# A change to a kernel

A Trainium2 kernel in raw Bass. Each change is traced through the code before it is run; then its result is given, and at the end why.

## The inputs

From the reference program:

~~~python
D_MODEL = 1024
BATCH = 1
SEQ = 512
DEPTH = 2
BRANCH_WIDTH = D_MODEL // 2
N_BRANCH = 3
POOL_WINDOWS = (2, 4, 8, 16)
POOL_GROUPS = len(POOL_WINDOWS)
POOL_WIDTH = BRANCH_WIDTH
POOL_GROUP_DIM = POOL_WIDTH // POOL_GROUPS
DA_HEAD_DIM = 64
DA_WIDTH = BRANCH_WIDTH
DA_HEADS = DA_WIDTH // (2 * DA_HEAD_DIM)
Q_BLOCK = 128
REL_BUCKETS = 32
REL_MAX_DIST = 128
RW_WIDTH = BRANCH_WIDTH
RW_HEAD_DIM = 64
RW_HEADS = RW_WIDTH // RW_HEAD_DIM
DECAY_RANK = 64
ICLR_RANK = 64
GATE_RANK = 128
RW_LOW = 2 * DECAY_RANK + 2 * ICLR_RANK + GATE_RANK
RW_SHIFT_WIDTH = 3 * RW_WIDTH + RW_LOW
RW_SPLITS = [RW_WIDTH, 2 * RW_WIDTH, 3 * RW_WIDTH,
             3 * RW_WIDTH + 2 * DECAY_RANK, 3 * RW_WIDTH + 2 * DECAY_RANK + 2 * ICLR_RANK]
GN_EPS = 64e-5
IN_SPLITS = [POOL_WIDTH, POOL_WIDTH + DA_WIDTH, POOL_WIDTH + 2 * DA_WIDTH,
             POOL_WIDTH + 3 * DA_WIDTH, POOL_WIDTH + 3 * DA_WIDTH + RW_SHIFT_WIDTH]
D_FF = 4 * D_MODEL
LN_EPS = 1e-5
CHUNK = 64
def setup_inputs(seed=0):
    out = dict(first_inputs(seed))
    for name, value in second_inputs(seed + 1).items():
        if name != "x":
            out[name + "_2"] = value
    return out
def setup_inputs(seed=0):
    import zlib
    import numpy as np
    out = dict(_drawn_inputs(seed))
    spreads = {}
    factors = {'ln0_b': 3.257,
     'pool_scale': 7.962,
     'da_lambda': 3.238,
     'da_subln_g': 8.0,
     'rw_w2': 8.0,
     'rw_a0': 8.0,
     'rw_a2': 2.734,
     'rw_k_k': 8.0,
     'rw_k_a': 8.0,
     'rw_r_k': 2.992,
     'rw_gn_g': 8.0,
     'rw_gn_b': 8.0,
     'b_gate': 8.0,
     'ln1_b': 3.347,
     'ln2_b': 3.345,
     'g_mix_2': 8.0,
     'b_in_2': 6.667,
     'qn_a_2': 8.0,
     'kn_a_2': 8.0,
     'qn_b_2': 8.0,
     'kn_b_2': 8.0,
     'rel_bias_2': 8.0,
     'g_ffn_2': 6.36}
    for name, (base, spread) in spreads.items():
        noise = np.random.default_rng([zlib.crc32(name.encode()), seed]).standard_normal(out[name].shape)
        drawn = base * np.exp(spread * noise) if base else spread * noise
        out[name] = jnp.asarray(drawn.astype(out[name].dtype))
    for name, factor in factors.items():
        out[name] = (out[name] * factor).astype(out[name].dtype)
    return out
~~~

## The kernel

This version passes the check below. Parts that the changes do not touch are left out, as marked.

~~~python
from contextlib import ExitStack
import math
import numpy as np
import concourse.bass as bass
from concourse import mybir
F32 = mybir.dt.float32
I32 = mybir.dt.int32
F32R = mybir.dt.float32r
ALU = mybir.AluOpType
ACT = mybir.ActivationFunctionType
AX = mybir.AxisListType
P = 128
S = 512
D = 1024
L = 2
TT = S // P
DT = D // P
RING = 2
UNIT = 4096
MODS = 6 * DT
MOD_SLOTS = 4
EARLY_GATES = 6
ALPHA = (2.0 * L) ** 0.25
LN_EPS = 1e-5
KAPPA = math.exp(-0.5)
GN_EPS = 64e-5
ROOT_GUESS = float(0x5f3759df)
POOL_WINDOWS = (2, 4, 8, 16)
PAD = 8
DH = 4
CH = 64
NC = S // CH
PAIRS = 4
GROUPS = 2 * PAIRS
AHEAD = 3
NSMALL = 1160
LEVELS = (2, 4, 8, 16, 32)
OFFSET = 12
AHEAD_BEATS = 7
UP_PIECE = 75
GU_PIECE = 56
HEAD = 4
ZT = 15
Z_ORDER = (4, 5, 6, 7, 12, 13, 14, 0, 1, 2, 3, 8, 9, 10, 11)
BIAS1 = S + 3 * P
FT1 = 32
FT2 = 22
TOPK = 128
TOP_STEPS = TOPK // 8 + 2
TOP_EARLY = 4
HQ = 8
NEG = -1.0e30
TAKEN = -3.0e38
EPS2 = 1e-6
INDEX_SCALE = (64 ** -0.5) * (8 ** -0.5)
UNITS1 = 35
UNITS2 = 31
X_LO = 27504
W_HI = X_LO + 4096
ARENA = W_HI + 4096 + 1000
UNITS = L * (UNITS1 + UNITS2)
def columns(spec):
    at, out = 0, {}
    for name, n in spec:
        out[name] = (at, at + n)
        at += n
    return out, at
CONST, NCONST = columns([
    ("ident", 128), ("ident2", 64), ("ones_head", 128), ("headsum", 2), ("expand", 512),
    ("gram0", 256), ("gram1", 256), ("first_L", 128), ("level0", 320), ("level1", 320),
    ("keep", 512), ("edge", 64), ("freq", 8)])
PACK1, NPACK1 = columns([
    ("w2", 512), ("a2", 512), ("g2", 512), ("lam", 256), ("lam_init", 1), ("lam_out", 1),
    ("pool_scale", 4), ("b_gate", 24), ("mu_prev", 15), ("mu_next", 15), ("w0", 8), ("a0", 8),
    ("k_k", 4), ("k_a", 4), ("r_k", 4), ("gn_g", 4), ("gn_b", 4), ("subln", 1),
    ("pool_w", 512)])
PACK2, NPACK2 = columns([
    ("b_rows", 2760), ("qn_a", 64), ("kn_a", 64), ("qn_b", 1), ("kn_b", 1), ("b_mod", 48), ("g_mix", 8), ("g_ffn", 8),
    ("b_gates", 16)])
def constants():
    c = np.zeros((P, NCONST), np.float32)
    def put(name, a):
        c[:a.shape[0], CONST[name][0]:CONST[name][0] + a.shape[1]] = a
    t = np.arange(CH)
    put("ident", np.eye(P))
    put("ident2", np.vstack([np.eye(CH)] * 2))
    put("ones_head", np.kron(np.eye(2), np.ones((CH, CH))))
    put("headsum", np.kron(np.eye(2), np.ones((CH, 1))))
    put("expand", np.kron(np.eye(8), np.ones((1, CH))))
    s_, t_ = t[:, None], t[None, :]
    for d, (strict, within) in enumerate([(s_ < t_, s_ <= t_), (s_ > t_, s_ >= t_)]):
        put(f"gram{d}", np.vstack([np.hstack([strict, within, strict, within])] * 2))
    low = lambda m: (t[:, None] // m == t[None, :] // m + 1) & (t[:, None] // (2 * m) == t[None, :] // (2 * m))
    one = np.eye(CH, dtype=bool)
    put("first_L", np.vstack([np.hstack([low(1) | one, low(1).T | one])] * 2))
    put("level0", np.vstack([np.hstack([low(m) | one for m in LEVELS])] * 2))
    put("level1", np.vstack([np.hstack([low(m).T | one for m in LEVELS])] * 2))
    put("keep", np.ones((P, 1)) * (np.arange(S) % CH != 0))
    edges = []
    for side in (np.arange(PAD), np.arange(S - PAD, S)):
        for w in POOL_WINDOWS:
            hi, lo = np.minimum(side + w - w // 2, S), np.maximum(side - w // 2, 0)
            edges.append(1.0 / (hi - lo))
    put("edge", np.ones((P, 1)) * np.concatenate(edges)[None])
    theta = np.float32(500000.0) ** (-np.arange(0, 16, 2, dtype=np.float32) / np.float32(16))
    put("freq", np.ones((P, 1)) * theta[None].astype(np.float32))
    return c
def rel_buckets():
    rel = np.arange(-(S - 1), S)
    n = np.abs(rel)
    starts = [8, 12, 16, 23, 32, 46, 64, 91]
    large = 7 + sum((n >= s).astype(int) for s in starts)
    return np.where(rel > 0, 16, 0) + np.where(n < 8, n, np.minimum(large, 15))
def beats_of(g):
    j, d = g // 2, g % 2
    b0, b1 = ((0, 1), (2, 3))[d]
    turned = [("v_rows", j, (6,))] if d == 0 else []
    out = [[("prep", g, (b0, b1))], [], [("prep_w", g, ())], [], [("prep_a", g, ())], [], [("prep_b", g, ()), ("prep_ar", g, ())],
           [("gram", g, 0, (b0, b1))], [("gram", g, 1, (b0, b1)), ("unit", g, ())], [("turned", g, 0, (6,))] + turned,
           [("x0", g, (b0,)), ("turned", g, 1, (b1,))], [("turned", g, 2, (6,))]]
    for n in range(len(LEVELS)):
        last = n == len(LEVELS) - 1
        banks_a, banks_x, banks_t = (b0,), (b0,) if n else (6,), (b0,) if n == 0 or last else (6,)
        out += [[("inv_a", g, n, banks_a)] + ([("r0", g, (6,))] if last else []),
                ([] if last else [("inv_x", g, n, banks_x)]) + [("inv_t", g, n, banks_t)]]
    out += [[("wu", g, (b0, b1))], [("mq", g, (b0, b1))], [("oo", g, ())]]
    out += [[("link", g, i, (4 + i % 2,) if i < NC - 1 else ())] for i in range(NC)]
    if g == GROUPS - 1:
        out[-2].append(("ring_back", ()))
    if d:
        out[-1].append(("y_out", j, (7,)))
    return out
def steps_first(layer):
    out = []
    def add(name, *args, banks=()):
        out.append((name, args, banks))
    flip = 0
    add("pack_load")
    if layer == 0:
        for tt in range(2):
            add("norm_h1", 2, tt, banks=("power",))
        for tt in range(2):
            add("norm_b", 2, tt)
            add("norm_h1", 2, tt + 2, banks=("power",))
            add("turn", 2, tt, banks=(0, 4))
            add("split", tt)
        add("late_loads")
        add("z_half", 0)
        for tt in range(2, TT):
            add("norm_b", 2, tt)
        add("split", 2)
        add("split", 3)
        add("turn", 2, 2, banks=(0, 4))
        add("z_half", 1)
        add("turn", 2, 3, banks=(0, 4))
        add("z_half", 2)
        add("z_half", 3)
    else:
        for i in range(HEAD):
            add("z_half", i)
    def project_one(name, i):
        nonlocal flip
        add(name, i, banks=((1, 5, 2, 6)[i] if i < HEAD else flip % 2,))
        flip += 1
    def project(name, n):
        for i in range(n):
            project_one(name, i)
    add("params")
    add("opened")
    for i in range(ZT):
        project_one("z", i)
        if i == 4:
            add("keys")
        if i in (5, 6, 7):
            add("kk_part", i - 5)
        if i == 8:
            add("kk_sum", banks=(2, "power"))
        if i == 7:
            add("low")
        if i == 10:
            add("kk_turn", banks=(3,))
        if i in (11, 12):
            for j in (2 * i - 22, 2 * i - 21):
                add("kk_scale", j, banks=(2 + j % 2,))
        if i == 11:
            add("prep", 0, banks=(4, 7))
        if i == 12:
            add("prep_w", 0)
            add("prep_a", 0)
        if i == 13:
            add("prep_b", 0)
            add("prep_ar", 0)
    late = {}
    for g in range(GROUPS):
        for n, beat in enumerate(beats_of(g)):
            if g or n >= AHEAD_BEATS:
                late.setdefault(OFFSET * g + n - AHEAD_BEATS, []).append(beat)
    for n in sorted(late):
        for beat in late[n]:
            for part in beat:
                add(*part[:-1], banks=part[-1])
    for j in range(PAIRS):
        add("gn_mean", j, banks=(j % 2,))
    add("gn", banks=(0,))
    behind = {("u", 1): [("gn_turn",)], ("u", 2): [("gn_out", 0)], ("u", 3): [("gn_out", 1)], ("q", 1): [("gn_out", 2)],
              ("q", 3): [("gn_out", 3)],
              ("k", 0): [("pool_mix", 0)], ("k", 1): [("pool_mix", 1), ("pool_lo", 0)],
              ("k", 2): [("pool_mix", 2), ("pool_lo", 1)], ("k", 3): [("pool_mix", 3), ("pool_lo", 2)]}
    for name in "uqk":
        for i in range(4):
            add(name, i, banks=(4 + i % 2,))
            for late_, *at_ in behind.get((name, i), []):
                add(late_, *at_, banks={"gn_turn": (1,), "gn_out": (0, 1, 2), "pool_mix": (sum(at_) % 2,)}.get(late_, ()))
    add("pool_lo", 3)
    add("v_open", banks=(2, 3, 4, 5))
    for i in range(4):
        add("v", i)
    for tt in range(TT):
        add("v_out", tt)
    add("att_qk", 0, banks=(2, 3))
    for n in range(DH * TT + 3):
        if n + 1 < DH * TT:
            add("att_qk", n + 1, banks=((2, 3), (4, 5))[(n + 1) % 2])
        if n < DH * TT:
            add("att_soft", n)
        if 2 <= n < DH * TT + 2:
            add("att_tr", n - 2, banks=((6, 0)[n % 2],))
        if n >= 3:
            add("att_pv", n - 3, banks=((7, 1)[n % 2],))
    add("att_norm", banks=("power",))
    for n in range(3):
        for dt in range(DT):
            add("gate", n, dt, banks=(2 + dt % 2,))
            for h in range(DH if (n, dt) == (0, 1) else 0):
                add("att_out", h, banks=(h % 2,))
            if n == 2 and dt in (2, 3, 4, 5):
                add("yc_split", dt - 2)
        for dt in range(DT):
            add("branch", n, dt, banks=(4 + dt % 2,))
            if n == 2 and dt:
                add("merge_split", dt - 1)
    add("merge_split", DT - 1)
    out_steps(add)
    for tt in range(TT):
        add("norm_h0", 0, tt)
    for tt in range(TT):
        add("out_tile", tt)
        if tt == TT - 1:
            add("up_half", 0)
        add("norm_h1", 0, tt, banks=("power",))
        if tt:
            add("turn", 0, tt - 1, banks=(0, 1))
        add("norm_b", 0, tt)
    for i in range(1, HEAD):
        if i == HEAD - 1:
            add("turn", 0, 3, banks=(0, 1))
        add("up_half", i)
    add("mod_open")
    chunk = 0
    for i in range(FT1):
        if i == 8 and layer == 0:
            add("setup")
        add("up", i, banks=(2 + i % (HEAD if i < HEAD else 2),))
        while i >= 2 and chunk < min(MODS, MODS * (i - 1) // (FT1 - 6)):
            add("mod", chunk)
            chunk += 1
        if FT1 - AHEAD - 1 <= i < FT1 - 1:
            add("hid_split", i - (FT1 - AHEAD - 1))
    add("next", 0)
    down_steps(add, FT1)
    for tt in range(TT):
        last = tt == TT - 1
        add("down_last", tt)
        if tt >= 2 and layer == 0:
            add("turn", 1, tt - 2, banks=(0, 4))
        if last and layer == 0:
            add("norm_b", 1, tt - 1)
            add("next", 4)
        if last:
            add("down_rest", tt)
        add("norm_h0", 1, tt)
        add("norm_h1", 1, tt, banks=("power",))
        if layer and tt:
            add("next", (3, 5, 8)[tt - 1])
        if last and layer == 0:
            add("next", 5)
            add("turn", 1, 2, banks=(0, 4))
            add("next", 6)
        if layer or tt != TT - 2:
            add("norm_b", 1, tt)
            add("next", ((2, 3, None, 7), (2, 4, 6, 9))[layer][tt])
    if layer == 0:
        add("turn", 1, 3, banks=(0, 4))
    out = with_splits(out, first_pieces(), {ZT: ("u", 0), UP_PIECE + HEAD: ("turn", 0, 3)},
                      {UP_PIECE + i: (("norm_h1", 0, 2), ("out_tile", 3), ("turn", 0, 2), ("turn", 0, 2))[i] for i in range(HEAD)}, HEAD)
    return number(out)
def apart(k, steps):
    early = [[("pack_load", ())], [("params", ())], [("split", (p,)) for p in range(AHEAD)], []] if k else []
    if 0 < k < L:
        half = [("z_half", (i,)) for i in range(HEAD)]
        early[2:] = [[("split", (0,))], [("split", (1,)), ("split", (2,))], [("split", (3,))], half[:1], half[1:3], half[3:]]
    if k >= L:
        def of(*what):
            names = {"split": lambda n: ("split", (n,)), "qa": lambda n: ("qa_tile", (n,)), "out": lambda n: ("rows_out", ("qa", n))}
            return [names.get(name, lambda n: (name, (0, n)))(n) for name, n in what]
        opened = [("rows_open", ("qa",))]
        if k == L:
            early[2:] = [of(("split", 0)), of(("square", 0), ("rms", 0)), of(("scaled", 0), ("split", 1), ("split", 2)),
                         of(("square", 1), ("rms", 1), ("turn2", 0), ("low2", 0)), of(("scaled", 1), ("split", 3)), [],
                         opened + of(("turn2", 1), ("square", 2), ("rms", 2), ("low2", 1), ("qa", 0)),
                         of(("scaled", 2), ("turn2", 2), ("low2", 2), ("qa", 1), ("square", 3), ("rms", 3), ("scaled", 3), ("out", 0),
                            ("split", 4), ("split", 5), ("turn2", 3), ("low2", 3), ("split", 6), ("qa", 2), ("out", 1), ("qa", 3),
                            ("out", 2))]
        else:
            early[2:] = [[], of(("square", 0), ("rms", 0)), of(("scaled", 0)), of(("square", 1), ("rms", 1)),
                         of(("split", 0), ("scaled", 1), ("square", 2), ("split", 1)), of(("turn2", 0)),
                         opened + of(("split", 2), ("split", 3), ("turn2", 1)),
                         of(("rms", 2), ("low2", 0), ("square", 3), ("low2", 1), ("rms", 3), ("scaled", 2), ("qa", 0), ("turn2", 2),
                            ("low2", 2), ("scaled", 3), ("qa", 1), ("out", 0), ("split", 4), ("split", 5), ("turn2", 3), ("low2", 3),
                            ("split", 6), ("qa", 2), ("out", 1), ("qa", 3), ("out", 2))]
    return early, [s_ for s_ in steps if s_ not in sum(early, [])]
def totals(steps, uses):
    times, banks = {}, [0] * 8
    for name, args in steps:
        times[name] = times.get(name, 0) + 1
    for which in uses.values():
        for b in which[0]:
            if b != "power":
                banks[b] += 1
    return times, banks, sum("power" in which[0] for which in uses.values())
def out_steps(add):
    add("out_open", 0, banks=(0, 1, 2, 3))
    for i in range(4):
        add("out", 0, i)
    add("out_open", 1, banks=(4, 5, 6, 7))
def down_steps(add, tiles):
    add("down_open", banks=tuple(range(8)))
    for m in range(tiles):
        if m == tiles // 2:
            add("next", 1)
        if m + AHEAD < tiles:
            add("hid_split", m + AHEAD)
        if m < (tiles - 1) // 4 * 4:
            add("down", m)
def tile_pieces(name, unit, n, args=()):
    return [((name, *args, i), unit + i // 4, DT, (0, DT), (i % 4 * P, i % 4 * P + P), ((name, *args, i), 0)) for i in range(n)]
def row_pieces(name, unit, args=(), width=512):
    return [((name, *args, i), unit, DT, (2 * i, 2 * i + 2), (0, width), None if i < 3 else ((name + "_open", *args), TT - 1))
            for i in range(4)]
def branch_pieces(n, unit):
    return [(("branch", n, 2 * j), unit, 4, (0, 4), (256 * j, 256 * j + 256), (("branch", n, 2 * j + 1), 0)) for j in range(4)]
def down_pieces(unit, tiles):
    last = (tiles - 1) // 4 * 4
    return [(("down", m) if m < last else ("down_last", 0), unit + m // 4, 4, (m % 4, m % 4 + 1), (0, D), None)
            for m in range(tiles)]
def first_pieces():
    out = tile_pieces("z", 0, ZT) + tile_pieces("u", 4, 4) + tile_pieces("q", 5, 4) + tile_pieces("k", 6, 4) + row_pieces("v", 7)
    for n in range(3):
        out += tile_pieces("gate", 8 + 3 * n, DT, (n,)) + branch_pieces(n, 10 + 3 * n)
    out += row_pieces("out", 17, (0,)) + tile_row_pieces(18)
    assert len(out) == UP_PIECE
    return out + tile_pieces("up", 19, FT1) + down_pieces(27, FT1)
def tile_row_pieces(unit):
    return [(("out_tile", 0), unit, DT, (2 * i, 2 * i + 2), (0, 512), (("out_open", 1), TT - 1)) for i in range(4)]
def with_splits(steps, pieces, floors, heads, placed=0):
    at = {(name,) + args: n for n, (name, args, _) in enumerate(steps)}
    first = [at[piece[0]] for piece in pieces]
    before, floor = {}, 0
    if ("split", placed - 1) not in at:
        steps = [("split", (p,), ()) for p in range(placed)] + steps
        at = {(name,) + args: n for n, (name, args, _) in enumerate(steps)}
        first = [at[piece[0]] for piece in pieces]
    for p in range(placed, len(pieces)):
        floor = max(floor, at[floors[p]] if p in floors else 0)
        here = at[heads[p]] if p in heads else max(floor, first[max(p - AHEAD, 0)])
        before.setdefault(here, []).append(("split", (p,), ()))
    return [x for n, step in enumerate(steps) for x in before.get(n, []) + [step]]
def number(steps):
    used, out, uses_of = {}, [], {}
    for name, args, banks in steps:
        uses = []
        for b in banks:
            uses.append(used.get(b, 0))
            used[b] = used.get(b, 0) + 1
        out.append((name, args))
        uses_of[(name,) + args] = (banks, uses)
    return out, uses_of
def steps_second():
    out = []
    def add(name, *args, banks=()):
        out.append((name, args, banks))
    def rows_of(name):
        add("rows_open", name, banks=(4, 5, 6, 7))
        for i in range(4):
            add("rows", name, i)
        for tt in range(TT):
            add("rows_out", name, tt)
# ... lines 398 to 407 left out
    def turns_of(name, n, banks=(2, 3)):
        for c in range(n):
            add("rows_T", name, c, banks=(banks[c % len(banks)],))
    rest = [(name, i, tt) for name in ("qb", "kb", "vb") for i in range(4) for tt in range(TT)]
    def more(n):
        for name, i, tt in rest[:n]:
            if (i, tt) == (0, 0):
                add("rows_open", name, banks=(4, 5, 6, 7))
            add(*(("rows", name, i) if tt == 0 else ("rows_more", name, i, tt)))
            if i == 3:
                add("rows_out", name, tt)
            if (i, tt) == (3, TT - 1):
                add("bias", name)
        del rest[:n]
# ... lines 422 to 562 left out
def build(nc, stream, x_in, consts, pack1, ln_rows, edge1, pack2, edge2, pos, c_in, ada, out):
    ctx = ExitStack()
    def sbuf(name, cols, dt=F32, rows=P):
        return ctx.enter_context(nc.sbuf_tensor(name, [rows, cols], dt))
    def placed(name, cols):
        at = -(-nc.sbuf_base // 32) * 32
        return sbuf(name, cols), at
    def float32r_over(name, at, start, cols):
        return nc.alloc_sbuf_tensor_at(name, [P, cols], F32R, offset=at + 4 * start)
# ... lines 572 to 579 left out
    arena, arena_at = placed("arena", ARENA)
    banks_all = ctx.enter_context(nc.psum_tensor("banks", [P, 8 * 512], F32))
    bank = [banks_all[:, 512 * b:512 * b + 512] for b in range(8)]
    def across(b):
        return banks_all[:, 512 * b + 256:512 * b + 768]
    def C(name, rows=P, first=0):
        a, b = CONST[name]
        return const[first:first + rows, a:b]
    def rows_tiles(t):
        return t[:, :].rearrange("p (k s) -> p k s", k=DT)
# ... lines 590 to 592 left out
    def tiny(n):
        small_at[0] += n
        assert small_at[0] <= NSMALL
        return small[:, small_at[0] - n:small_at[0]]
    def sem(name):
        return ctx.enter_context(nc.semaphore(name))
# ... lines 599 to 615 left out
    def unit_of(ring_, n, k):
        s_ = n % RING
        return ring_[:, s_ * UNIT:(s_ + 1) * UNIT].rearrange("p (k c) -> p k c", k=k)
# ... lines 619 to 628 left out
    def pair_product(out_, left, right, start, stop):
        first = nc.tensor.matmul(out_, left[1], right[0], start=start, stop=False)
        low = nc.tensor.matmul(out_, left[0], right[1], start=False, stop=False)
        return first, low, nc.tensor.matmul(out_, left[0], right[0], start=False, stop=stop)
# ... lines 633 to 637 left out
        def __init__(self, eng, before):
            self.eng, self.before = eng, before
        def wait_ge(self, s_, value):
            value += self.before.get(s_.name, 0)
            if value > 0:
                self.eng.wait_ge(s_, value)
        def drain(self):
            return self.eng.drain()
        def dma_start(self, *args, **kw):
            return self.eng.dma_start(*args, **kw)
    class Feed:
        def __init__(self, base, pieces, hid_, tiles, pairs, heads):
            self.base, self.pieces, self.hid, self.tiles, self.pairs = base, pieces, hid_, tiles, pairs
            self.heads = {first + i: (memory, i) for first, memory in heads.items() for i in range(HEAD)}
            self.at = {}
            for p, piece in enumerate(pieces):
                self.at.setdefault(piece[0], p)
            self.down = len(pieces) - tiles
            self.counted = {}
            for p, piece in enumerate(pieces):
                if piece[5] is None:
                    self.counted[p] = len(self.counted) + 1
        def unit(self, p):
            return self.pieces[p][1]
        def raw(self, p, memory=ring):
            _, unit, k, (r0, r1), (c0, c1), _ = self.pieces[p]
            return unit_of(memory, self.base + unit, k)[:, r0:r1, c0:c1]
        def wait_loaded(self, eng, unit):
            eng.wait_ge(slot_loaded[(self.base + unit) % RING], 16 * ((self.base + unit) // RING + 1))
        def hi(self, p):
            _, _, _, (r0, r1), (c0, c1), _ = self.pieces[p]
            memory, at_ = self.heads.get(p, (hi_ring, p % 4))
            a = memory[:, at_ * 1024:at_ * 1024 + (r1 - r0) * (c1 - c0)]
            return a.rearrange("p (k c) -> p k c", k=r1 - r0)
        def held_before(self, p):
            if p in self.heads:
                return None
            p -= 4
            p -= 4 if p in self.heads else 0
            return p if p >= 0 else None
        def weights(self, p):
            return self.hi(p), self.raw(p, ring_r)
        def hid_pair(self, m):
            a = self.pairs[:, (m % 4) * 1024:(m % 4 + 1) * 1024]
            return a[:, 0:512], a[:, 512:1024]
        def wait_used(self, eng, uses, p):
            if self.pieces[p][5] is None:
                eng.wait_ge(piece_used, self.counted[p])
            else:
                step, i = self.pieces[p][5]
                eng.wait_ge(bank_full[uses[step][0][i]], uses[step][1][i] + 1)
    def feed_scalar(act, feed, name, n, uses, hid_done):
        if name == "split":
            if n == 0 or feed.unit(n) != feed.unit(n - 1):
                feed.wait_loaded(act, feed.unit(n))
            if n >= 4 and feed.held_before(n) is not None:
                feed.wait_used(act, uses, feed.held_before(n))
            nc.scalar.activation(feed.hi(n), feed.raw(n), ACT.Copy).then_inc(split_hi, 1)
        else:
            if n >= 4:
                feed.wait_used(act, uses, feed.down + n - 4)
            hid_done(n)
            nc.scalar.activation(feed.hid_pair(n)[0], feed.hid[:, n, :], ACT.Copy).then_inc(hid_hi, 1)
    def feed_gpsimd(pool, feed, n):
        pool.wait_ge(split_hi, n + 1)
        nc.gpsimd.tensor_tensor(feed.raw(n, ring_r), feed.raw(n), feed.hi(n).bitcast(F32), ALU.subtract).then_inc(split_lo, 1)
    def feed_vector(dve, feed, n):
        dve.wait_ge(hid_hi, n + 1)
        hi, lo = feed.hid_pair(n)
        nc.vector.tensor_tensor(lo, feed.hid[:, n, :], hi.bitcast(F32), ALU.subtract).then_inc(hid_lo, 1)
    def feed_product(pe, feed, p, out_, begin, right, col=0, part=None, tokens=slice(0, S)):
        if not part:
            pe.wait_ge(split_lo, p + 1)
        release = begin(feed.unit(p))
        w = feed.weights(p)
        k = w[0].shape[1]
        for t in range(k) if part is None else range(2 * part, 2 * part + 2):
            first, _, last = pair_product(out_, [a[:, t, col:col + P] for a in w], [a[:, t, tokens] for a in right],
                                       t == 0, t == k - 1)
            if release and t == 0:
                first.then_inc(weights_used, 1)
        return last
    def feed_rows(pe, feed, p, i, banks, left, begin):
        pe.wait_ge(split_lo, p + 1)
        release = begin(feed.unit(p))
        w = feed.weights(p)
        for tt in range(TT):
# ... lines 725 to 733 left out
        if i < 3:
            last.then_inc(piece_used, 1)
    def feed_row_tile(pe, feed, p, tt, left, begin, turned=()):
        for i in range(4):
            if i % 2 == 0:
                for banks, use in turned:
                    pe.wait_ge(bank_free[banks[i // 2]], use[i // 2] + 1)
            if tt == 0:
                pe.wait_ge(split_lo, p + i + 1)
            release = begin(feed.unit(p))
            w = feed.weights(p + i)
            for t in range(2):
# ... lines 746 to 750 left out
    def feed_row_part(pe, feed, p, i, tt, b, left, begin):
        if tt == 0:
            pe.wait_ge(split_lo, p + 1)
        release = begin(feed.unit(p))
        w = feed.weights(p)
        for t in range(2):
# ... lines 757 to 764 left out
    def feed_down(pe, feed, name, n, uses, begin):
# ... lines 766 to 768 left out
        if name == "down":
            pe.wait_ge(split_lo, feed.down + n + 1)
            pe.wait_ge(hid_lo, n + 1)
            release = begin(feed.unit(feed.down + n))
            w, h_ = [a[:, 0, :] for a in feed.weights(feed.down + n)], feed.hid_pair(n)
            for half in range(2):
# ... lines 775 to 788 left out
        for half, m in order_:
            if (n, half) == (0, 0):
                pe.wait_ge(split_lo, feed.down + m + 1)
                pe.wait_ge(hid_lo, m + 1)
            release = begin(feed.unit(feed.down + m))
            w, h_ = [a[:, 0, :] for a in feed.weights(feed.down + m)], feed.hid_pair(m)
            first, low, last = pair_product(bank[n + 4 * half][:, :], [a[:, n * P:(n + 1) * P] for a in h_],
# ... lines 796 to 802 left out
    def chain(eng, step):
        n = 0
        def link(ins):
            nonlocal n
            ins.then_inc(step, 1)
            n += 1
            eng.wait_ge(step, n)
        return link
    def drained(eng, uses, *step, only=None):
        for i, (b, n) in enumerate(zip(*uses[step])):
            if b != "power" and only in (None, i):
                eng.wait_ge(bank_free[b], n + 1)
    def meet(eng, k):
        if k:
            eng.drain().then_inc(engines_done, 1)
            eng.wait_ge(engines_done, 4 * k)
    def region(start, tiles, cols=S):
        return arena[:, start:start + tiles * cols].rearrange("p (t c) -> p t c", t=tiles)
    pack = arena[:, 0:NPACK1]
    def K(name, i=0, n=None):
        a, b = PACK1[name]
        return pack[:, a + i:(b if n is None else a + i + n)]
# ... lines 825 to 827 left out
    def chunks(a, n):
        return a.rearrange("p (c a t) -> p c a t", c=NC, a=n)
    ARI = [arena[:, free + 1536 * n:free + 1536 * n + 1536].rearrange("p (a t) -> p a t", a=3) for n in range(3)]
    V = [arena[:, a_:a_ + 512].rearrange("p (q e k) -> p q e k", q=4, e=2) for a_ in (16744, 17256)]
    BB = [arena[:, a_:a_ + 1024].rearrange("p (a t) -> p a t", a=2) for a_ in (17768, 18792)]
    X, XT, T1 = [[arena[:, a_ + 512 * d:a_ + 512 * d + 512].rearrange("p (b t) -> p b t", b=8) for d in range(2)]
                 for a_ in (19816, 20840, 21864)]
    GM = [ring[:, 3072 * d:3072 * d + 3072].rearrange("p (q e b a t) -> p q e b a t", q=4, e=2, b=2, a=3) for d in range(2)]
    WU = [ring[:, 6144 + 1024 * d:7168 + 1024 * d].rearrange("p (q e a t) -> p q e a t", q=4, e=2, a=2) for d in range(2)]
    AR0 = [arena[:, a_:a_ + 1024].rearrange("p (q e a t) -> p q e a t", q=4, e=2, a=2) for a_ in (22888, W_HI)]
    QM = [chunks(arena[:, a_:a_ + 1024], 2) for a_ in (W_HI + 1024, W_HI + 2048)]
# ... lines 839 to 908 left out
    HALVES = [(a, b) for a in range(2) for b in range(2)]
    def halves(g):
        return 17 * (g // 2) + 9 * (g % 2)
    def side(i):
        return slice(64 * i, 64 * i + 64)
    def wide(name, level):
        return name == "inv_t" and level in (0, len(LEVELS) - 1) or name in ("inv_a", "inv_x") and level > 0
    def first_tensor(pe, k_, layer, uses):
        feed = feed1[layer]
        seen = {}
        def mm(out_, lhsT, rhs, start, stop):
            return nc.tensor.matmul(out_, lhsT, rhs, start=start, stop=stop)
        def take(b, n):
            pe.wait_ge(bank_free[b], n)
        def begin(n):
            if n in seen:
                return False
            seen[n] = True
            feed.wait_loaded(pe, n)
            return n > 0 and n not in (3, 4)
        def step(name, *args):
# ... lines 930 to 932 left out
            if name == "z_half":
# ... lines 934 to 937 left out
                elif args[0] == 0:
                    for turned in (0, 4):
                        pe.wait_ge(bank_free[turned], 2 - TT)
                feed_product(pe, feed, feed.at["z", args[0]], bank[b][:, 0:S // 2], begin, x_pair, tokens=slice(0, S // 2))
            elif name in ("z", "u", "q", "k"):
# ... lines 943 to 955 left out
            elif name in ("kk_part", "kk_sum", "gn"):
# ... lines 957 to 966 left out
                if name != "kk_part":
                    ins.then_inc(bank_full[b], 1)
            elif name in ("kk_turn", "gn_turn"):
                b, n = banks[0], use[0]
                take(b, n)
                if name == "kk_turn":
                    pe.wait_ge(power_ready, uses[("kk_sum",)][1][-1] + 1)
                else:
# ... lines 975 to 977 left out
                ins.then_inc(bank_full[b], 1)
            elif name == "kk_scale":
                j, b = args[0], banks[0]
                take(b, use[0])
                drained(pe, uses, "kk_turn")
                mm(bank[b][:, :], C("expand", 8)[:, j * P:(j + 1) * P], temp[0:8, 4, :], True, True).then_inc(bank_full[b], 1)
            elif name == "v_rows":
# ... lines 985 to 989 left out
                ins.then_inc(bank_full[b], 1)
            elif name == "prep":
                g = args[0]
                j, d = g // 2, g % 2
# ... lines 994 to 1000 left out
            elif name == "gram":
                g, n = args
                A, B = ARI[g % 3], BB[g % 2]
# ... lines 1004 to 1007 left out
                for i in range(2):
                    for part in range(2):
                        for p_, e in HALVES:
# ... lines 1011 to 1014 left out
                            if (i, part, p_) == (1, 1, 1):
                                ins.then_inc(bank_full[banks[e]], 1)
            elif name == "turned":
                g, which = args
                b = banks[0]
# ... lines 1020 to 1024 left out
            elif name in ("x0", "r0", "inv_a", "inv_x", "inv_t"):
# ... lines 1026 to 1030 left out
                elif name == "r0":
                    drained(pe, uses, "gram", g, 1)
                    drained(pe, uses, "v_rows", g // 2)
                elif name != "inv_a":
# ... lines 1035 to 1055 left out
            elif name == "wu":
                g, d = args[0], args[0] % 2
                for b, m in zip(banks, use):
                    take(b, m)
                drained(pe, uses, "turned", g, 0)
                drained(pe, uses, "r0", g)
                drained(pe, uses, "inv_t", g, len(LEVELS) - 1)
# ... lines 1063 to 1070 left out
            elif name == "mq":
# ... lines 1072 to 1074 left out
                drained(pe, uses, "wu", g)
                drained(pe, uses, "turned", g, 1)
                for q in range(4):
                    for e, p_ in HALVES:
# ... lines 1079 to 1082 left out
            elif name == "oo":
                g, d, j = args[0], args[0] % 2, args[0] // 2
                (y_bank,), (y_use,) = uses[("y_out", j)]
                if d == 0:
                    take(y_bank, y_use)
                drained(pe, uses, "turned", g, 2)
                drained(pe, uses, "wu", g)
                for p_ in range(2):
# ... lines 1091 to 1242 left out
    def last_read(act):
        act.wait_ge(bank_full[2 * TT - 1], 0)
    def normed(layer, which, tt):
        return ((which + 1) % 3 if layer == 0 else which) * TT + tt + 1
    def turn_scalar(act, tt, banks, use):
        for i in range(2):
            act.wait_ge(bank_full[banks[i]], use[i] + 1)
            nc.scalar.activation(x_pair[0][:, 4 * i:4 * i + 4, tt * P:(tt + 1) * P],
                                 bank[banks[i]][:, :].rearrange("p (k s) -> p k s", k=4), ACT.Copy).then_inc(turned_hi, 1)
    def turn_vector(dve, tt, banks, turned):
        here = slice(tt * P, (tt + 1) * P)
        for i in range(2):
            dve.wait_ge(turned_hi, turned + i + 1)
            nc.vector.tensor_tensor(x_pair[1][:, 4 * i:4 * i + 4, here], bank[banks[i]][:, :].rearrange("p (k s) -> p k s", k=4),
                                    x_pair[0][:, 4 * i:4 * i + 4, here].bitcast(F32), ALU.subtract).then_inc(bank_free[banks[i]], 1)
    def first_scalar(act, k_, layer, uses, link):
        feed = feed1[layer]
        def filled(b, n):
            act.wait_ge(bank_full[b], n + 1)
        def f(out_, in_, func, **kw):
            return nc.scalar.activation(out_, in_, func, **kw)
        def step(name, *args):
# ... lines 1265 to 1307 left out
            elif name == "v_rows":
                filled(b, n)
                f(V[args[0] % 2], bank[b][:, :].rearrange("p (q e k) -> p q e k", q=4, e=2), ACT.Copy).then_inc(bank_free[b], 1)
            elif name == "prep":
                g = args[0]
                j, d = g // 2, g % 2
                act.wait_ge(prep_ab, g)
                for i in range(2):
                    filled(banks[i], use[i])
                    col = i * 8 + d * 4 + j
                    f(temp[:, i, :], bank[banks[i]][:, :], ACT.Tanh, scale=0.5,
                      bias=half_w0[:, col:col + 1]).then_inc(bank_free[banks[i]], 1)
            elif name == "prep_a":
                g = args[0]
                d = g % 2
# ... lines 1323 to 1327 left out
                f(temp[:, 2, :], temp[:, 2, :], ACT.Exp, scale=KAPPA).then_inc(prep_exp, 1)
            elif name == "turned":
                g, which = args
                d = g % 2
# ... lines 1332 to 1450 left out
    def load_late(act):
        b = CONST["ident"][1]
        act.dma_start(pack, pack1[0:P, :]).then_inc(pack_loaded, 16)
        act.dma_start(const[:, b:], consts[:, b:]).then_inc(const_loaded, 16)
    def load_chunk(act, layer, j):
        at_ = (layer * MODS + j) * P
        act.dma_start(mod_slot[j % MOD_SLOTS], ada[at_:at_ + P, :]).then_inc(mod_loaded[j % MOD_SLOTS], 16)
# ... lines 1458 to 1484 left out
    def first_vector(dve, k_, layer, uses, link):
        feed = feed1[layer]
        V = nc.vector
        def filled(b, n):
            dve.wait_ge(bank_full[b], n + 1)
        def again(b, n):
            dve.wait_ge(bank_free[b], n + 1)
        def cols(ap, n, k):
            return ap.rearrange("p (c t) -> p c t", c=n)
        def step(name, *args):
# ... lines 1495 to 1549 left out
            elif name == "kk_sum":
                filled(b, n)
                V.tensor_scalar(power, bank[b][:, 0:32], 1e-24, None, ALU.max).then_inc(bank_free[b], 1)
            elif name == "kk_turn":
                filled(b, n)
                V.tensor_copy(temp[0:8, 4, :], bank[b][0:8, :]).then_inc(bank_free[b], 1)
            elif name == "kk_scale":
                j = args[0]
                filled(b, n)
                V.tensor_tensor(yc[:, j, :], yc[:, j, :], bank[b][:, :], ALU.mult).then_inc(bank_free[b], 1)
            elif name == "prep_w":
                g = args[0]
                d = g % 2
                t0, t1, t2, t3 = [temp[:, i, :] for i in range(4)]
                for i in range(2):
                    again(uses[("prep", g)][0][i], uses[("prep", g)][1][i])
                link(V.tensor_scalar(t0, t0, 0.5, 0.5, ALU.mult, ALU.add))
                link(V.tensor_tensor_scan(t2, C("keep"), t0, 0.0, ALU.mult, ALU.add))
                if d == 0:
                    V.tensor_tensor(t3, t2, t0, ALU.subtract).then_inc(prep_sum, 1)
                else:
                    total = cols(t2, NC, CH)[:, :, CH - 1:CH].to_broadcast([P, NC, CH])
                    link(V.tensor_tensor(cols(t3, NC, CH), total, cols(t2, NC, CH), ALU.subtract))
                    V.tensor_tensor(t2, t3, t0, ALU.add).then_inc(prep_sum, 1)
            elif name == "prep_a":
                g = args[0]
                j, t1, t5 = g // 2, temp[:, 1, :], temp[:, 5, :]
# ... lines 1577 to 1579 left out
                if g % 2 == 0:
                    drained(dve, uses, "kk_scale", j)
                link(V.tensor_tensor(t1, t1, yc[:, j, :], ALU.mult))
            elif name == "prep_b":
                g = args[0]
                t1, t2, t5 = temp[:, 1, :], temp[:, 2, :], temp[:, 5, :]
                dve.wait_ge(prep_exp, g + 1)
                if g >= 2:
                    for which in (1, 2):
                        drained(dve, uses, "turned", g - 2, which)
                V.tensor_tensor(BB[g % 2][:, 1, :], t5, t2, ALU.mult)
                V.tensor_tensor(BB[g % 2][:, 0, :], t1, t2, ALU.mult)
            elif name == "prep_ar":
                g = args[0]
                j, t3, t4 = g // 2, temp[:, 3, :], temp[:, 4, :]
                if g >= 3:
                    drained(dve, uses, "turned", g - 3, 0)
                A = ARI[g % 3]
                V.scalar_tensor_tensor(out=A[:, 0, :], in0=yc[:, j, :], scalar=-1.0, in1=t3,
                                       op0=ALU.mult, op1=ALU.mult)
                V.tensor_tensor(A[:, 1, :], z[:, j, :], t4, ALU.mult).then_inc(prep_ab, 1)
            elif name == "gram":
                g, n = args
                mask = C(f"gram{g % 2}").rearrange("p (b t) -> p b t", b=2).unsqueeze(1).to_broadcast([P, 2, 2, P])
                for e in range(2):
                    dve.wait_ge(bank_full[banks[e]], use[e] + 1)
                    V.tensor_tensor(GM[g % 2][:, 2 * n:2 * n + 2, e, :, 0:2, :].rearrange("p q b a t -> p q b (a t)"),
                                    bank[banks[e]][:, :].rearrange("p (q b t) -> p q b t", q=2, b=2), mask, ALU.mult)\
                        .then_inc(bank_free[banks[e]], 1)
            elif name == "unit":
                g, d = args[0], args[0] % 2
                for n in range(2):
                    drained(dve, uses, "gram", g, n)
                low_t = GM[d][:, :, :, 0, 0, :].rearrange("p q e t -> p (q e) t")
                up = C("first_L")[:, 64 * (1 - d):64 * (2 - d)]
# ... lines 1615 to 1673 left out
            elif name == "pool_mix":
# ... lines 1675 to 1679 left out
                A, B, U = pool_tmp[:, 0, :], pool_tmp[:, 1, :], u_pad[:, g, :]
# ... lines 1681 to 1687 left out
                F = (A, B, A, B)[g]
# ... lines 1689 to 1802 left out
    def K2(name, i=0, n=None):
        a, b = PACK2[name]
        return pack_b[:, a + i:(b if n is None else a + i + n)]
# ... lines 1806 to 1832 left out
    def gate2_at(k, dt):
        return gates2_early[dt] if k == 0 and dt < EARLY_GATES else gates2[:, dt, :]
    def rel2_at(h):
        return rel2[:, (h + HQ // 2) % HQ, :]
# ... lines 1837 to 1881 left out
    LATE = ("qb", "kb", "vb")
    staged_order = ["qa", "qi", "misc", "qb", "kb"]
    HEADS_LATE = ("qb", "kb")
    def stage_use(uses, name):
        return [("rows_open", name)]
    ROWS = {"qa": (0, 512), "qi": (512, 512), "misc": (2560, 200), "qb": (1024, 512), "kb": (1536, 512), "vb": (2048, 512)}
    TWO_PI = (6.28125, 0.0019350051879882812, 2 * math.pi - 6.28125 - 0.0019350051879882812)
    ROUND = 12582912.0
    def setup_scalar(act):
        act.wait_ge(angles_ready, 1)
        nc.scalar.activation(rope_cs, angle, ACT.Sin)
    def setup_vector(dve, link):
        V = nc.vector
# ... lines 1895 to 1910 left out
        def mm(out_, lhsT, rhs, start, stop):
            return nc.tensor.matmul(out_, lhsT, rhs, start=start, stop=stop)
        def take(b, n):
            pe.wait_ge(bank_free[b], n)
        def begin(n):
            if n in seen:
                return False
            seen[n] = True
            feed.wait_loaded(pe, n)
            return n > 0
# ... lines 1921 to 2057 left out
    def second_scalar(act, k_, layer, uses, link):
        feed = feed2[layer]
        def f(out_, in_, func, **kw):
            return nc.scalar.activation(out_, in_, func, **kw)
        def step(name, *args):
# ... lines 2063 to 2066 left out
            def filled(b_=None, n_=None):
                act.wait_ge(bank_full[b if b_ is None else b_], (n if b_ is None else n_) + 1)
# ... lines 2069 to 2159 left out
            elif name == "s_turn":
                a, qt = args
                filled()
                here = slice(qt * P, (qt + 1) * P)
                turned = bank[b][:, :].rearrange("p (c q) -> p c q", c=4)
                if a == 0:
                    f(y2_value[:, :, here], turned, ACT.Copy).then_inc(bank_free[b], 1)
                else:
                    f(y2_hi[1][:, :, here], turned, ACT.Copy).then_inc(branch_hi, 1)
                if a == 0 and qt == TT - 1:
                    act.dma_start(arena[:, 13104:15152], edge2[layer * P:(layer + 1) * P, HQ // 2 * S:HQ * S]).then_inc(rel_loaded_2, 16)
# ... lines 2171 to 2227 left out
    def second_vector(dve, k_, layer, uses, link):
        feed = feed2[layer]
        V = nc.vector
        def power_of(proj):
            return power_kb if proj == "kb" else power
        def again(b_, n_):
            dve.wait_ge(bank_free[b_], n_ + 1)
# ... lines 2235 to 2239 left out
            def filled(b_=None, n_=None):
                dve.wait_ge(bank_full[b if b_ is None else b_], (n if b_ is None else n_) + 1)
# ... lines 2242 to 2497 left out
    phases, before = [], {}
# ... lines 2499 to 2504 left out
    def perform(eng, first_program, second_program, *extra):
        programs = [(first_program if first else second_program)(Side(eng, begun), k, layer, uses, *extra)
                    for k, (first, layer, _, _, uses, begun) in enumerate(phases)]
        for k, phase in enumerate(phases):
            for name, args in phase[3]:
                if name != "next":
                    programs[k](name, *args)
                elif k + 1 < len(phases):
                    for early, its_args in phases[k + 1][2][args[0]]:
                        programs[k + 1](early, *its_args)
    block = ctx.enter_context(nc.Block())
    @block.sync
    def _(sp):
        for tt in range(TT):
            sp.dma_start(x_tok[:, tt, :], x_in[tt * P:(tt + 1) * P, :]).then_inc(x_loaded[tt], 16)
        with sp.Fori(0, UNITS // RING) as r:
            for s_ in range(RING):
                sp.wait_ge(weights_used, r * RING + (s_ + 1))
                sp.dma_start(ring[:, s_ * UNIT:(s_ + 1) * UNIT],
                             stream[bass.ds(r * (RING * P) + s_ * P, P), :]).then_inc(slot_loaded[s_], 16)
    @block.tensor
    def _(pe):
        pe.sem_inc(weights_used, RING)
        perform(pe, first_tensor, second_tensor)
    @block.scalar
    def _(act):
        a, b = CONST["ident"]
        act.dma_start(const[:, a:b], consts[:, a:b]).then_inc(ident_loaded, 16)
        act.dma_start(rows, ln_rows[2 * L * P:(2 * L + 1) * P, :]).then_inc(rows_loaded, 16)
        act.dma_start(pos_i[:, :], pos).then_inc(aux_loaded, 16)
        perform(act, first_scalar, second_scalar, chain(act, act_step))
        act.wait_ge(out_stored, 16 * TT)
    @block.gpsimd
    def _(pool):
        nc.gpsimd.memset(half_minus, -0.5).then_inc(setup_done, 1)
        pool.wait_ge(setup_done, 1)
        perform(pool, first_gpsimd, second_gpsimd)
    @block.vector
    def _(dve):
        perform(dve, first_vector, second_vector, chain(dve, dve_step))
    ctx.close()
def unit_rows(w, width):
    k = w.shape[0] // P
    u = np.zeros((P, UNIT // width, width), np.float32)
    u[:, :k, :w.shape[1]] = w.reshape(k, P, w.shape[1]).transpose(1, 0, 2)
    return u.reshape(P, UNIT)
def columns_of(v):
    return v.reshape(-1, P).T
# ... lines 2553 to 2567 left out
def first_pack(i, l):
    lam_init = 0.8 - 0.6 * math.exp(-0.3 * l)
    rep = lambda a: np.broadcast_to(a.reshape(1, -1), (P, a.size))
    parts = [i["rw_w2"][l].reshape(P, 512), i["rw_a2"][l].reshape(P, 512), i["rw_g2"][l], rep(i["da_lambda"][l]), np.full((P, 1), lam_init, np.float32),
             np.full((P, 1), 1.0 - lam_init, np.float32)]
    for name in ("pool_scale", "b_gate", "rw_mu_prev", "rw_mu_next", "rw_w0", "rw_a0", "rw_k_k", "rw_k_a", "rw_r_k",
                 "rw_gn_g", "rw_gn_b", "da_subln_g"):
        parts.append(columns_of(i[name][l].reshape(-1)))
    parts.append(i["pool_w"][l].transpose(1, 0, 2).reshape(P, 512))
    return np.concatenate(parts, axis=1).astype(np.float32, copy=False)
# ... lines 2578 to 2595 left out
def second_pack(i, l):
    rep = lambda a: np.broadcast_to(a.reshape(1, -1), (P, a.size))
    b, ada = i["b_in_2"][l], i["b_ada_2"][l]
    parts = [rep(b[0:512]), rep(b[640:1152]), rep(b[1224:2760]), rep(np.concatenate([b[512:640], b[1152:1224]]))]
    parts += [rep(i[n][l]) for n in ("qn_a_2", "kn_a_2")]
    parts += [columns_of(np.tile(i[n][l], 2)) for n in ("qn_b_2", "kn_b_2")]
    parts += [columns_of(ada), columns_of(i["g_mix_2"][l]), columns_of(i["g_ffn_2"][l]), columns_of(b[2760:])]
    return np.concatenate(parts, axis=1)
def second_biases(i, l):
    apart = np.arange(P)[:, None] - np.arange(S)[None, :] + S - P
    return i["rel_bias_2"][l][:, np.clip(apart, -63, 256) + 63].transpose(1, 0, 2).reshape(P, HQ * S)
def kernel(**inputs):
# ... lines 2608 to 2637 left out
    for name, a in arrays.items():
        a = arrays[name] = np.ascontiguousarray(a)
        t[name] = nc.dram_tensor(name, a.shape, mybir.dt.from_np(a.dtype), kind="ExternalInput").ap()
    t["out"] = nc.dram_tensor("out", (S, D), F32, kind="ExternalOutput").ap()
# ... lines 2642 to 2646 left out
~~~

## The check

Each version is built for the chip and then run in the instruction-level simulator with its race detector on. The run must end, and the outputs must be finite and agree with the reference within bounds. A version can fail by a data race, a semaphore race, a deadlock, NaN or inf, wrong values, a read of memory that it has not written, or a refusal by the build. The simulator fills memory that was never written with NaN and refuses most reads of bytes that still belong to an earlier tile. The race detector takes semaphore waits and drains, with what follows from them, as order. Queue order serves between TensorE's matmuls and transposes, except in the row-tile case below; on another engine it does not order a compute instruction's write after an earlier compute instruction's read, whatever the distance. It also counts as data races, when nothing orders them, two engines on one PSUM bank and 32-partition quadrant, reads included; two matmuls from different row tiles of one tiling mode into one bank and quadrant; and two Pool instructions in which different Q7 cores both read or both write the same 16 partitions, the cores being counted from each operand's start partition. A wait on an engine's compute instruction covers its earlier compute instructions. Most reads of SBUF or PSUM bytes last written under another tensor's name are refused, padding included.

## Change 1, to the kernel above

~~~diff
--- before.py
+++ after.py
@@ -116,7 +116,7 @@
     b0, b1 = ((0, 1), (2, 3))[d]
     turned = [("v_rows", j, (6,))] if d == 0 else []
     out = [[("prep", g, (b0, b1))], [], [("prep_w", g, ())], [], [("prep_a", g, ())], [], [("prep_b", g, ()), ("prep_ar", g, ())],
-           [("gram", g, 0, (b0, b1))], [("gram", g, 1, (b0, b1)), ("unit", g, ())], [("turned", g, 0, (6,))] + turned,
+           [("gram", g, 0, (b0, b1))], [("gram", g, 1, (b0, b1) if g else (4, 5)), ("unit", g, ())], [("turned", g, 0, (6,))] + turned,
            [("x0", g, (b0,)), ("turned", g, 1, (b1,))], [("turned", g, 2, (6,))]]
     for n in range(len(LEVELS)):
         last = n == len(LEVELS) - 1
@@ -173,21 +173,19 @@
             add("keys")
         if i in (5, 6, 7):
             add("kk_part", i - 5)
-        if i == 8:
+        if i == 7:
             add("kk_sum", banks=(2, "power"))
-        if i == 7:
             add("low")
+        if i == 9:
+            add("kk_turn", banks=(3,))
+        if i in (10, 11, 12, 13):
+            add("kk_scale", i - 10, banks=(2 + i % 2,))
         if i == 10:
-            add("kk_turn", banks=(3,))
-        if i in (11, 12):
-            for j in (2 * i - 22, 2 * i - 21):
-                add("kk_scale", j, banks=(2 + j % 2,))
+            add("prep", 0, banks=(4, 7))
+            add("prep_w", 0)
         if i == 11:
-            add("prep", 0, banks=(4, 7))
+            add("prep_a", 0)
         if i == 12:
-            add("prep_w", 0)
-            add("prep_a", 0)
-        if i == 13:
             add("prep_b", 0)
             add("prep_ar", 0)
     late = {}
~~~

### Trace

1. Hunks in order.
 - `beats_of`: `("gram", 0, 1)` moves from banks (0, 1) to (4, 5). This changes the use numbers of banks 0, 1, 4 and 5.
 - `steps_first`: `kk_sum` (bank 2 and power) moves from i=8 to i=7, before `low`.
 - `kk_turn` (bank 3) moves from i=10 to i=9.
 - `kk_scale` 0..3 become one per trip at i=10, 11, 12, 13, in banks 2, 3, 2, 3.
 - `prep` 0 and `prep_w` 0 move to i=10, `prep_a` 0 to i=11, and `prep_b` 0 and `prep_ar` 0 to i=12.

2. Gram banks: does anything still assume (0, 1)? The Tensor engine signals `bank_full[banks[e]]`. Vector reads `bank[banks[e]]` and frees `bank_free[banks[e]]`. `unit` uses `drained(dve, uses, "gram", g, n)`, which looks the banks up. `number` counts uses by emission order: bank 4 goes to `prep` 0, then gram (0, 1), and to the links much later; bank 5 has z 1 before it. Totals come from `uses`. The printed lines are consistent; the take lines of gram and x0 are left out.

3. `kk_sum` at i=7: are its parts there? Order at i=7 is z 7, `kk_part` 2, `kk_sum`, `low`. Parts 0, 1, 2 come at i=5, 6, 7, so all precede it. Bank 2 was last used by z 2, and its number stays the same because nothing else uses bank 2 between the old and new places. `kk_turn` at i=9 still waits `power_ready` for `kk_sum`'s power use, so the root is complete.

4. `kk_turn` to `kk_scale`: Vector writes `temp[0:8, 4, :]` and frees bank 3. The Tensor engine runs `drained(pe, uses, "kk_turn")` before reading `temp[0:8, 4, :]` as the moving operand of each `kk_scale`. That is the read after write. Bank use: scale 0 bank 2, scale 1 bank 3, scale 2 bank 2 after scale 0 is freed, scale 3 bank 3 after scale 1 is freed. This closes.

5. Who else touches `temp[:, 4, :]`? `prep_ar` has `t3, t4 = temp[:, 3, :], temp[:, 4, :]` and multiplies `z[:, j, :]` by t4 over 128 partitions. So t4 must be filled by `prep` work before `prep_ar`. Vector `prep_w` names only t0..t3, `prep_a` t1 and t5, `prep_b` t1, t2, t5. Scalar `prep` writes `temp[:, i, :]` for i=0, 1. What remains is Scalar `prep_a`, whose first lines are left out and whose printed last line is `f(temp[:, 2, :], temp[:, 2, :], ACT.Exp, scale=KAPPA).then_inc(prep_exp, 1)`. The write itself is not printed, but its place is bounded: it belongs to group 0's decay factors, after `prep_w`, and must be done before `prep_ar` 0.

6. What ordered this in the old program? Vector order was kk_scale 0, 1 (i=11), kk_scale 2, 3, `prep_w` 0, `prep_a` 0 (i=12). Each Vector `kk_scale` waits `bank_full`, so all four Tensor reads of `temp[0:8, 4, :]` had finished before Vector raised `prep_sum` to 1 in `prep_w`. A Scalar exponent of the sums comes after `prep_sum`, hence after all four reads.

7. New Vector order: kk_turn (9), kk_scale 0, `prep_w` 0 (10), kk_scale 1, `prep_a` 0 (11), kk_scale 2, `prep_b` 0, `prep_ar` 0 (12), kk_scale 3 (13). When `prep_sum` becomes 1 only scale 0 is known to be read. Scalar may then overwrite t4. Scales 1, 2 and 3 still read `temp[0:8, 4, :]` on the Tensor engine. Vector's `drained(dve, uses, "kk_scale", j)` has j=0, so it covers scale 0 alone.

8. Does another chain order them? Before scale 2 the Tensor engine waits bank 2 free from scale 0; before scale 3, bank 3 free from scale 1. The z waits concern banks 0 and 1 from two tiles earlier. None of these is signalled by Scalar's t4 write, and `prep` 0's bank_full precedes the scales after 0. So the write is unordered with the later reads. Had a hidden line made Scalar wait for scale 3, Vector would stick at `prep_ar` 0 before freeing or reaching scale 3, unless the wait was on `bank_full`; no such wait was needed before. In time, t4 is due for `prep_ar` at i=12, while scale 3 is issued after z 13, so the reciprocal norms may also be already lost on rows 0..7.

9. Remaining place: `yc`. `prep_a` 0 and `prep_ar` 0 read `yc[:, 0, :]`, which scale 0 has finished; the drain on scale 0 covers it. Scales 1..3 touch other tiles. `prep` at i=10 needs `low` from i=7, still earlier.

10. Weighing: bank renumbering and the earlier `kk_sum` hold. The staging row `temp[0:8, 4, :]` is now reused as t4 while `kk_scale` 1..3 still need it. The forecast is a data race between Scalar's t4 write and the Tensor reads. Wrong values would be its consequence, met second.

Verdict before the run: it fails with a data race (chance of passing: 5 in 100).

### Result

The version failed with a data race.

~~~text
RaceCondition: Single-core race (core 0)
WRITE(arena) without proper synchronization with prior op READ(arena) which is PE instruction #440, but this WRITE is only synchronized with PE instructions through #439.
Prior Instruction I-610 :  PE Matmult wait:S[bank3_free]>=1 out=[dt.float32@banks_set+1536:[[4096, 128], [1, 512]]] in=[dt.float32@arena_set+25960:[[36696, 8], [1, 512]], dt.float32@const_set+450:[[2698, 8], [1, 128]]] start_tensor_calc=True stop_tensor_calc=True tile_size=(32, 128) tile_position=(0, 0)  update:S[bank3_full]++1
Current Instruction I-25906 : ACT Activation out=[dt.float32@arena_set+25960:[[36696, 128], [1, 512]]] in=[dt.float32@arena_set+24936:[[36696, 128], [1, 512]], 0, -0.6065306597126334, 0] func=ActivationFunctionType.Exp 
~~~

## Trying a fix

Step 7 found it: ACT's Exp writes slot 4 at 25960 while PE #440, kk_scale 1 (constant column 450, bank 3), is covered only through #439. All four scales must precede `prep_w` 0 on Vector; pairing them at i=10 and 11 supplies this without guessing at free arena space.

~~~diff
--- before.py
+++ after.py
@@ -179,10 +179,11 @@
         if i == 9:
             add("kk_turn", banks=(3,))
-        if i in (10, 11, 12, 13):
-            add("kk_scale", i - 10, banks=(2 + i % 2,))
+        if i in (10, 11):
+            for j in (2 * i - 20, 2 * i - 19):
+                add("kk_scale", j, banks=(2 + j % 2,))
         if i == 10:
             add("prep", 0, banks=(4, 7))
+        if i == 11:
             add("prep_w", 0)
-        if i == 11:
             add("prep_a", 0)
         if i == 12:
~~~

Vector waits for every `kk_scale` result before `prep_w` 0 raises `prep_sum`, so the Exp into slot 4 comes after all four reads. Banks 2 and 3 still alternate, and `prep_b` and `prep_ar` stay at i=12. The order among these steps is the passing one, one trip earlier. The open risks are the left-out waits of `kk_sum` at i=7 and of group 0's second gram in banks 4 and 5; they look smaller than the fault cured. Chance of passing: 77 in 100.

The patched version passed the check.

The run confirms that pairing the scales ahead of `prep_w` 0 cures the race; the patched version was not run on a chip. It gives up one scale per trip, and `prep_w` 0 comes one trip later than the change had it. "All four scales must precede `prep_w` 0" is stricter than the rule: their reads of slot 4 must be ordered before the Exp that writes it, which a Scalar wait on the `bank_full` of the last scale before that Exp would also give. A free staging row would be another cure. That the Exp follows `prep_sum` rests on a left-out wait.

## Why change 1 failed

The rule comes from the message: a write needs synchronization that covers another engine's earlier read. Before the change, Vector waited for `bank_full` of all four scales and then raised `prep_sum` in `prep_w` 0, so a Scalar wait on that, likely in the left-out lines, covered the four reads. A chip could be harmed too: the Trainium skill's architecture page calls unsynchronised concurrent access to the same memory a real hazard.

The trace in hindsight. The forecast was right. Steps 5 to 7 decided it: the staging row is also t4, the old Vector order put four scales before `prep_sum`, and the new order puts one. The message names scale 1, the first of the three exposed reads; scales 2 and 3 were open by the same order, not run separately.

Step 2's list for bank 4 is incomplete: in layer 0 the `turn` steps, with `banks=(0, 4)`, use it four times before `prep` 0. The numbering still comes from `number`, so its finding stands.

Step 8 names the wrong place for its supposed stall. The wait on `prep_exp` stands in `prep_b`, but Vector would stop even before `prep_b` 0 and `prep_ar` 0, at z 12, where it waits for the bank that Scalar's z 12, held behind `prep_a` 0, has not freed; the finding of the step does not change.

Step 5 placed the t4 write by inference from left-out lines; the message confirms a Scalar Exp. Step 6 also assumed an unseen Scalar wait on `prep_sum`. The patched version keeps the gram banks (4, 5) and the early `kk_sum`, so for the simulator neither of those was a fault, as steps 2 and 3 found.

To carry over. When steps that share scratch rows are moved against each other, list every reader of each row on every engine. Check that the waits before the next write still cover the last of those reads on each engine, not only the first.
